# A change to a kernel

A Trainium2 kernel in raw Bass. Each change is traced through the code before it is run; then its result is given, and at the end why.

## The inputs

From the reference program:

~~~python
D_MODEL = 1024
BATCH = 1
SEQ = 1024
DEPTH = 1
DEC_BATCH = 8
DEC_SEQ = 1
PAST_LEN = 8192
PAGE_SIZE = 128
D_POOL = D_MODEL // 2
D_MLSTM = D_MODEL - D_POOL
POOL_WINDOWS = (2, 4, 8, 16)
POOL_GROUPS = len(POOL_WINDOWS)
POOL_GC = D_POOL // POOL_GROUPS
POOL_BUF = max(POOL_WINDOWS) - 1
NH = 4
DH = D_MLSTM // NH
MLSTM_CHUNK = 64
D_FF = 4 * D_MODEL
IN_DIM = D_POOL + 4 * D_MLSTM + 2 * NH
ALPHA = (2.0 * DEPTH) ** 0.25
BETA = (8.0 * DEPTH) ** -0.25
LN_EPS = 1e-5
kernel_name = "hymba_pool_mlstm_deepnorm_step"
_drawn_inputs = setup_inputs
def setup_inputs(seed: int = 0) -> dict:
    key = jax.random.key(seed)
    ks = jax.random.split(key, 24)
    nrm = jax.random.normal
    f32 = jnp.float32
    x_prompt = nrm(ks[0], (BATCH, SEQ, D_MODEL), f32)
    x_sample = nrm(ks[1], (DEC_BATCH, DEC_SEQ, D_MODEL), f32)
    state_pool = nrm(ks[2], (DEPTH, DEC_BATCH, POOL_BUF, D_POOL), f32)
    state_C = 0.5 * nrm(ks[3], (DEPTH, DEC_BATCH, NH, DH, DH), f32)
    state_n = 0.5 * nrm(ks[4], (DEPTH, DEC_BATCH, NH, DH), f32)
    state_m = nrm(ks[5], (DEPTH, DEC_BATCH, NH), f32)
    w_in = nrm(ks[6], (DEPTH, D_MODEL, IN_DIM), f32) * D_MODEL ** -0.5
    i_bias = 0.1 * nrm(ks[7], (DEPTH, NH), f32)
    f_bias = jnp.broadcast_to(jnp.linspace(3.0, 6.0, NH, dtype=f32), (DEPTH, NH)) + 0.1 * nrm(ks[8], (DEPTH, NH), f32)
    b_gate = jnp.concatenate([i_bias, f_bias], axis=-1)
    w_pool = nrm(ks[9], (DEPTH, POOL_GROUPS, POOL_GC, POOL_GC), f32) * POOL_GC ** -0.5
    pool_scale = 1.0 + 0.02 * nrm(ks[10], (DEPTH, D_POOL), f32)
    w_out = nrm(ks[11], (DEPTH, D_MODEL, D_MODEL), f32) * (D_MODEL ** -0.5) * BETA
    ln1_g = 1.0 + 0.02 * nrm(ks[12], (DEPTH, D_MODEL), f32)
    ln1_b = 0.02 * nrm(ks[13], (DEPTH, D_MODEL), f32)
    w_ff1 = nrm(ks[14], (DEPTH, D_MODEL, D_FF), f32) * D_MODEL ** -0.5
    b_ff1 = 0.02 * nrm(ks[15], (DEPTH, D_FF), f32)
    w_ff2 = nrm(ks[16], (DEPTH, D_FF, D_MODEL), f32) * (D_FF ** -0.5) * BETA
    b_ff2 = 0.02 * nrm(ks[17], (DEPTH, D_MODEL), f32)
    ln2_g = 1.0 + 0.02 * nrm(ks[18], (DEPTH, D_MODEL), f32)
    ln2_b = 0.02 * nrm(ks[19], (DEPTH, D_MODEL), f32)
    return {"x_prompt": x_prompt, "x_sample": x_sample,
            "state_pool": state_pool, "state_C": state_C, "state_n": state_n, "state_m": state_m,
            "w_in": w_in, "b_gate": b_gate, "w_pool": w_pool, "pool_scale": pool_scale,
            "w_out": w_out, "ln1_g": ln1_g, "ln1_b": ln1_b, "w_ff1": w_ff1, "b_ff1": b_ff1,
            "w_ff2": w_ff2, "b_ff2": b_ff2, "ln2_g": ln2_g, "ln2_b": ln2_b}
def setup_inputs(seed=0):
    import zlib
    import numpy as np
    out = dict(_drawn_inputs(seed))
    spreads = {}
    factors = {'pool_scale': 21.752,
     'ln1_g': 2.777,
     'b_ff1': 4.704,
     'b_ff2': 18.593,
     'ln2_g': 8.333,
     'ln2_b': 8.223,
     'ln1_b': 6.832}
    for name, (base, spread) in spreads.items():
        noise = np.random.default_rng([zlib.crc32(name.encode()), seed]).standard_normal(out[name].shape)
        drawn = base * np.exp(spread * noise) if base else spread * noise
        out[name] = jnp.asarray(drawn.astype(out[name].dtype))
    for name, factor in factors.items():
        out[name] = (out[name] * factor).astype(out[name].dtype)
    return out
~~~

## The kernel

This version passes the check below. Parts that the changes do not touch are left out, as marked.

~~~python
from contextlib import ExitStack
import concourse.bass as bass
from concourse import mybir
F32, F32R = mybir.dt.float32, mybir.dt.float32r
ACT = mybir.ActivationFunctionType
ALU = mybir.AluOpType
AX = mybir.AxisListType
P = 128
SEQ, NS = 1024, 8
D = 1024
KC = D // P
NT = SEQ + NS
NBLK = 3
BLK = NT // NBLK
NH, DH = 4, 128
WINDOWS = (2, 4, 8, 16)
NBUF = max(WINDOWS) - 1
# ... lines 18 to 21 left out
HALF = NT // 2
# ... lines 23 to 27 left out
UW = 256
ALPHA = 2.0 ** 0.25
EPS = 1e-5
TILES = [(BLK * b + P * j, min(P, BLK - P * j)) for b in range(NBLK) for j in range(3)]
PROJ = [("A", 0), ("B", 0), ("A", 1), ("B", 1), ("A", 2), ("B", 2), ("A", 3), ("B", 3), ("U", 1), ("U", 0)]
U_OUT = 1 + len(PROJ)
SU0, SU1 = 3, 9
NPP = 8
U_FFN = U_OUT + NBLK * (D // UW)
# ... lines 37 to 43 stand in the diff
    with ctx:
        base = (nc.sbuf_base + 63) // 64 * 64
        R = {}
        def at(name, shape, off, dt=F32):
            size = 4
            for s in shape[1:]:
                size *= s
            R[name] = off + size
            return nc.alloc_sbuf_tensor_at(name, shape, dt, offset=base + off)
        XROW = NT * 4
        o_xh, o_xl, o_r1 = 0, KC * XROW, 2 * KC * XROW
        o_r2 = 3 * KC * XROW
        o_raw = 4 * KC * XROW
# ... lines 57 to 59 left out
        XH = at("x_hi", [P, KC, NT], o_xh, F32R)
        XL = at("x_lo", [P, KC, NT], o_xl, F32R)
        Y = at("y_acc", [P, KC, NT], o_r1)
        RAW = at("w_raw", [P, 2, KC * UW], o_raw)
        WH = at("w_hi", [P, 2, KC * UW], o_wh, F32R)
        WL = at("w_lo", [P, 2, KC * UW], o_wl, F32R)
# ... lines 66 to 77 left out
        SH = [at(f"s_hi{q}", [P, 4, 4 * P], o_raw + SLOT * q + 14336, F32R) for q in range(2)]
# ... lines 79 to 88 left out
        SPN = at("state_pool_nat", [P, 4 * P], o_r2 + 3 * XROW + 16384)
        CN = at("const_nat", [P, P], o_r2 + 3 * XROW + 16384 + 2048)
        SPT = at("state_pool_T", [P, 4, NS, NBUF], o_r2 + 4096)
        row = lambda name, ch: at(name, [P, NT], o_r1 + ch * XROW)
        RC = row("gate_rows", 0)
        TI, TF, TBS = row("row_i", 1), row("row_f", 2), row("row_b", 3)
# ... lines 95 to 106 left out
        WSUM = put("win_state", [P, 4, NS])
# ... lines 108 to 126 left out
        CST = put("const_T", [P, 92])
# ... lines 128 to 130 left out
        o_ring = R["t4_place_b"] - 4 * P * 8
        WS = at("w_sum", [P, 2, KC * UW], o_wl)
        RL = at("w_raw_lo", [P, 2, KC * UW], o_raw, F32R)
        o_t3 = o_r2 + 6 * XROW
        def t_rows(name, rows, off):
            return at(name, [P, rows, BLK], off), at(name + "_r", [P, rows, BLK], off, F32R)
        TY, TYR = t_rows("t_rows", 12, o_r1)
        TR, TRR = t_rows("t_rows_b", 6, o_t3)
        TW, TWR = t_rows("t_rows_c", 3, R["win_a"] - 4 * (8 + NT))
        TB4, TB4R = t_rows("t_rows_d", 2, o_ring)
# ... lines 141 to 146 stand in the diff
        RP = at("state_qC", [P, P], R["probs"] - 1024)
        HC = at("h_blk", [P, 2, 4, BLK], o_fa + 4096)
        HT = at("h_unit", [P, 2, NT], o_fa)
        TMP = at("up_tmp", [P, 2, HALF], o_fa + 2 * XROW)
        TU = at("t_out", [P, 2, HALF], o_fa + 2 * XROW + 2 * HALF * 4)
# ... lines 152 to 163 left out
        two = [ctx.enter_context(nc.psum_tensor(f"bank{i}", [P, 2, 512], F32)) for i in range(4)]
        bank = [two[i // 2][:, i % 2, :] for i in range(8)]
        PA, PC, PD = [two[2], two[0]], two[3], two[1]
        B_, S_, T_, D_, N_ = bank[3:8]
        def sem(name):
            return ctx.enter_context(nc.semaphore(name))
        raw_in = [sem("raw_in0"), sem("raw_in1")]
        hi_done, lo_done = sem("hi_done"), sem("lo_done")
        gemm_done, gemm_read = sem("gemm_done"), sem("gemm_read")
        x_in = [sem(f"x_in{t}") for t in range(len(TILES))]
        small_in, bias_in, consts = sem("small_in"), sem("bias_in"), sem("consts")
        xT_ready, x_hi, x_lo = sem("xT_ready"), sem("x_hi_done"), sem("x_lo_done")
        stT_ready, stT_read = sem("stT_ready"), sem("stT_read")
        act_row, dve_row = sem("act_row"), sem("dve_row")
        colT, colT_read = sem("colT"), sem("colT_read")
        pool_step, smp_kept, wsum_ready = sem("pool_step"), sem("smp_kept"), sem("wsum_ready")
        s_ready, kvT_ready = sem("s_ready"), sem("kvT_ready")
        rows_out, bc_in = sem("rows_out"), [sem(f"bc_in{x}") for x in range(2)]
        dC_ready, num_ready = sem("dC_ready"), sem("num_ready")
        E_ready, Em_ready, v_ready = sem("E_ready"), sem("Em_ready"), sem("v_ready")
        hn_ready, P_ready, kw_ready, qi_ready = sem("hn_ready"), sem("P_ready"), sem("kw_ready"), sem("qi_ready")
        C_ready, den_ready, r_ready, y_ready = sem("C_ready"), sem("den_ready"), sem("r_ready"), sem("y_ready")
        ncol_ready, state_out = sem("ncol_ready"), sem("state_out")
# ... lines 187 to 193 stand in the diff
        kvs_T, kvs_read = sem("kvs_T"), sem("kvs_read")
        C_new, c_out = sem("C_new"), sem("c_out")
        pooled, mixed, mixed_read = sem("pooled"), sem("mixed"), sem("mixed_read")
        nat_T, nat_read, nat_out, outs = sem("nat_T"), sem("nat_read"), sem("nat_out"), sem("outs")
# ... lines 198 to 224 left out
        def wslot(t, s):
            return t[:, (s + 1) % 2, :].rearrange("p (k n) -> p k n", k=KC)
        def gslot(t):
            return t[:, 1, 0:KC * GATE_ROWS].rearrange("p (k n) -> p k n", k=KC)
# ... lines 229 to 290 left out
        def t_part(x, lo, k0, k1, raw=False):
# ... lines 292 to 310 left out
        def blk(b):
            return slice(BLK * b, BLK * (b + 1))
        w_in_v = a["w_in"][0].rearrange("(k p) n -> p k n", p=P)
# ... lines 314 to 316 left out
        hs_v = nc.dram_tensor("h_first", (FG // P, P, NT), F32, kind="Internal").ap().rearrange("c p n -> p c n")
        ops_v = nc.dram_tensor("h_ops", (NOP, NSU, P, HALF), F32, kind="Internal").ap().rearrange("x u p n -> x p u n")
        w2q_v = w2_v[:, 4:32, :].rearrange("p (u e) n -> p u e n", e=2)
        W2R, W2L, W2H = [DR[0], DR[5]], [DL[0], DL[5]], [DL[1], DL[3]]
        G1, B1, B2, PS, BF = 0, 8, 16, 24, 28
        n0T = CST[:, 60:92].rearrange("p (b h) -> p h b", h=NH)
        pr, sa = slice(0, SEQ), slice(SEQ, NT)
# ... lines 324 to 330 stand in the diff
        RAW_AT.append(raw_count[U_FFN % 2] + 16)
        def ffn_raw(i):
            return raw_count[(U_FFN + i) % 2] + 16 * (i // 2 + 1)
        def token_dma(eng, tile, dram_p, dram_s, t, to_sbuf, s):
# ... lines 335 to 346 left out
        def pair(p):
            h, j = p // PAIRS, p % PAIRS
            return h, j, slice(2 * P * j, 2 * P * (j + 1))
        def gap_pair(u, i):
# ... lines 351 to 357 stand in the diff
        L2_BANK = (6, 0, 6, 0, 6, 0, 6, 0, 4)
        LN2_EARLY = {9: 0, 11: 1, 13: 2, 17: 3, 19: 4, 21: 5}
        @block.sync
        def _(sp):
            for t in range(3):
                token_dma(sp, XNAT[0:TILES[t][1], t, :], a["x_prompt"], a["x_sample"], t, True, x_in[t])
            with nc.allow_non_contiguous_dma(reason="eight gate columns"):
                sp.dma_start(wslot(RAW, 0)[:, :, 0:2 * NH], w_in_v[:, :, 2560:2568]).then_inc(raw_in[0], 16)
            for t in range(3, len(TILES)):
                token_dma(sp, XNAT[0:TILES[t][1], t, :], a["x_prompt"], a["x_sample"], t, True, x_in[t])
# ... lines 368 to 376 left out
            def block1(t, x):
                return t[:, 0:4, blk(1)].bitcast(F32), b12_d[x]
            for u in range(1, U_OUT):
                kind, j = PROJ[u - 1]
                if u == SU0 - 1:
                    sp.wait_ge(x_lo, 2 * len(TILES))
                    for x, t in enumerate((XH, XL)):
                        sb, dr = block1(t, x)
                        sp.dma_start(dr, sb).then_inc(b12_out, 16)
                if by_seven(u - 2):
                    sp.wait_ge(gemm_done, outputs_to(u - 2))
                elif u >= 2:
                    sp.wait_ge(lo_done, u - 1)
                slot = wslot(RAW, u)
# ... lines 391 to 399 stand in the diff
                    sp.wait_ge(b12_out, 48)
                    sp.wait_ge(ps_done, NPP * (SU1 - 1 - SU0) + 5)
                    for x, t in enumerate((XH, XL)):
                        sb, dr = block1(t, x)
                        sp.dma_start(sb, dr).then_inc(b12_in, 16)
            for u in range(U_OUT, U_FFN):
                j = (u - U_OUT) % (D // UW)
                sp.wait_ge(lo_done, u - 1)
                sp.dma_start(wslot(RAW, u), w_out_v[:, :, UW * j:UW * (j + 1)]).then_inc(raw_in[u % 2], 16)
            for i in range(NCL):
                s = U_FFN + i
                sp.wait_ge(lo_done, s - 1)
                sp.dma_start(wslot(RAW, s), w1_v[:, :, UW * i:UW * (i + 1)]).then_inc(raw_in[s % 2], 16)
# ... lines 413 to 443 left out
            sp.wait_ge(lo_done, U_FFN + 2)
            load_unit(0, 0)
            for b in range(NBLK):
                sp.wait_ge(sq_c, 4 * (b + 1))
                sp.dma_start(hs_v[:, 0:4, blk(b)], HC[:, b % 2, :, :]).then_inc(hc_out[b % 2], 16)
            sp.wait_ge(gemm_done, N_OUT + 12)
# ... lines 450 to 477 left out
            for t in range(1, NOP * len(GROUPS)):
# ... lines 479 to 500 left out
                elif i in (5, 6) and not more:
                    cs = slice(HALF * (i - 5), HALF * (i - 4))
# ... lines 503 to 505 left out
                    sp.dma_start(HR[:, :, cs], hs_v[:, :, cs]).then_inc(h_in[i - 5], 16)
# ... lines 507 to 521 left out
        def _(pool):
# ... lines 523 to 530 left out
            for name, n in (("ln1_g", 8), ("ln1_b", 8), ("b_ff2", 8), ("pool_scale", 4), ("b_ff1", 32)):
                pool.dma_start(CN[r:r + n, :], a[name][0].rearrange("(n p) -> n p", p=P)).then_inc(small_in, 16)
                r += n
            pool.dma_start(CN[r:r + 32, :], a["state_n"][0].rearrange("b h d -> (b h) d")).then_inc(small_in, 16)
# ... lines 535 to 538 left out
            pool.wait_ge(xT_ready, 2 * len(TILES) - 1)
            pool.dma_start(SPN[0:NS * NBUF, :], a["state_pool"][0].rearrange("b r c -> (b r) c")).then_inc(small_in, 16)
            pool.wait_ge(xT_ready, 2 * len(TILES))
# ... lines 542 to 545 left out
            pool.dma_start(a["pool_s"][0, :, 0:NBUF - 1, :], a["state_pool"][0, :, 1:NBUF, :]).then_inc(outs, 16)
            def keep(h, js):
                for j in js:
                    pool.wait_ge(gemm_read, N_GATE + 12 * h + (4, 6, 10)[j])
# ... lines 550 to 558 left out
            pool.wait_ge(dve_row, ROW_NEGM)
# ... lines 560 to 563 left out
            pool.wait_ge(dve_row, ROW_Z)
# ... lines 565 to 567 left out
            for h in range(NH):
# ... lines 569 to 586 left out
                if h == NH - 2:
                    pool.wait_ge(num_ready, PAIRS * (NH - 1))
                    pool.wait_ge(gemm_done, outputs_to(SU1 - 1))
                    pool.dma_start(WP[:, :, :], a["w_pool"][0].rearrange("g c d -> c g d")).then_inc(small_in, 16)
# ... lines 591 to 593 left out
            pool.dma_start(a["pool_p"][0, 0, :, :], UN[0:NBUF, :]).then_inc(nat_out, 16)
            pool.dma_start(a["pool_s"][0, :, NBUF - 1, :], UN[NBUF:NBUF + NS, :]).then_inc(nat_out, 16)
            pool.wait_ge(nat_read, 2)
            for h in range(NH):
                pool.dma_start(a["n_s"][0, :, h, :], NN[NS * h:NS * (h + 1), :]).then_inc(nat_out, 16)
# ... lines 599 to 631 left out
        def _(act):
            A = nc.scalar.activation
            def split_hi(u):
                act.wait_ge(raw_in[u % 2], RAW_AT[u])
                if u >= 2:
                    act.wait_ge(gemm_done, outputs_to(u - 2))
                if u == 0:
                    act.wait_ge(dve_row, ROW_PAD)
                    A(gslot(WH)[:, :, 0:NH], wslot(RAW, 0)[:, :, 0:NH], ACT.Copy)
                    A(gslot(WH)[:, :, 32:32 + NH], wslot(RAW, 0)[:, :, NH:2 * NH], ACT.Copy).then_inc(hi_done, 1)
                else:
                    A(WH[:, (u + 1) % 2, :], RAW[:, (u + 1) % 2, :], ACT.Copy).then_inc(hi_done, 1)
            act.wait_ge(consts, 2)
            A(SMALL[:, 3:4], ONES[:, 0:1], ACT.Copy)
            for s in range(2 * len(TILES)):
                t0, n = TILES[s // 2]
                act.wait_ge(xT_ready, s + 1)
                A(XH[:, 4 * (s % 2):4 * (s % 2) + 4, t0:t0 + n],
# ... lines 650 to 666 stand in the diff
                n = N_GATE + 6 * (u - 1) + i
                act.wait_ge(gemm_done, n + 1)
                src = bank[n % 3][:, 0:BLK]
                if kind == "U":
                    A(Y[:, UCH[u, f], blk(b)], src, ACT.Copy).then_inc(gemm_read, 1)
                elif kind == "A":
                    if j >= 2 and i == 0:
                        act.wait_ge(smp_kept, 3 * (j - 1))
                    A(QKV[j % 2][:, f, blk(b)], src, ACT.Copy, scale=(DH ** -0.5 if f else 1.0)).then_inc(gemm_read, 1)
                elif f == 0:
# ... lines 677 to 689 stand in the diff
            act.wait_ge(dve_row, ROW_Z)
            act.wait_ge(consts, 4)
            A(RC[32:32 + NH, :], TZ[0:NH, :], ACT.Exp).then_inc(act_row, 1)
            A(RC[96:96 + NH, :], TM[0:NH, :], ACT.Exp, scale=-1.0).then_inc(act_row, 1)
            act.wait_ge(dve_row, ROW_W)
# ... lines 695 to 714 left out
            def ps_hi_12(v):
                act.wait_ge(raw_in[v % 2], RAW_AT[v])
                act.wait_ge(gemm_done, outputs_to(v - 2))
                A(by_k(place(WH, v, 0, 2)), wslot(RAW, v)[:, :, 0:P], ACT.Copy).then_inc(ps_hi, 1)
            def ps_hi_34(v):
                act.wait_ge(ps_sum, at_su(v)(4, 2))
                A(place(WH, v, 2, 2), place(WS, v, 0, 2), ACT.Copy).then_inc(hi_done, 1)
# ... lines 722 to 726 left out
            def seven(u):
# ... lines 728 to 731 left out
                def copy(f, b, src, func=ACT.Copy):
                    A(ps_out(u, f, b), src[:, 0:BLK], func, scale=k_scale if f else 1.0).then_inc(gemm_read, 1)
# ... lines 734 to 746 left out
                A(place(WH, u, 0), place(WS, u, 3), ACT.Copy).then_inc(ps_hi, 1)
# ... lines 748 to 750 left out
                A(place(WH, u, 2), place(WS, u, 2), ACT.Copy).then_inc(ps_hi, 1)
# ... lines 752 to 754 left out
                A(by_k(place(WH, u, 3)), quarter(u, 2), ACT.Copy).then_inc(ps_hi, 1)
                act.wait_ge(gemm_done, n0 + 1)
                copy(0, 2, bank[3])
                A(by_k(place(WH, u, 1)), quarter(u, 3), ACT.Copy).then_inc(ps_hi, 1)
# ... lines 759 to 768 left out
                act.wait_ge(gemm_done, n0 + 6)
# ... lines 770 to 779 left out
            def t_hi_parts(i):
# ... lines 781 to 788 left out
                elif i == 5:
                    act.wait_ge(tx_sum, N_TSUM[1])
                    A(XH[:, 0:4, blk(1)], XLS[:, 0:4, blk(1)], ACT.Copy).then_inc(tx_hi, 1)
            for u in range(1, U_OUT):
# ... lines 793 to 800 left out
                for i in range(3 if u == 1 else 0, 6):
# ... lines 802 to 810 left out
                    if u == 9 and i == 2:
                        act.wait_ge(kvs_T, 1)
                        A(SN[0:32, :, :], B_[0:32, 0:384].rearrange("p (i n) -> p i n", i=3), ACT.Copy).then_inc(kvs_read, 1)
            def cat_hi_part(b, heads):
# ... lines 815 to 821 left out
                A(XH[:, ks, blk(b)], Y[:, ks, blk(b)], ACT.Copy).then_inc(cat_hi, 1)
            for i, g in enumerate((3, 2, 1, 0)):
                for b in range(NBLK):
                    act.wait_ge(mixed, 3 * i + b + 1)
                    A(Y[:, g, blk(b)], bank[b][:, 0:BLK], ACT.Copy, scale=CST[:, PS + g:PS + g + 1]).then_inc(mixed_read, 1)
# ... lines 827 to 829 left out
            def ffn_hi(i):
                s = U_FFN + i
                act.wait_ge(raw_in[s % 2], ffn_raw(i))
                act.wait_ge(gemm_done, outputs_to(s - 2))
                A(WH[:, (s + 1) % 2, :], RAW[:, (s + 1) % 2, :], ACT.Copy).then_inc(hi_done, 1)
            def mix_evac(u, f):
                b, j = (u - U_OUT) // 4, (u - U_OUT) % 4
                n = N_PROJ + 2 * (u - U_OUT) + f
                act.wait_ge(gemm_done, n + 1)
                if f == 0 and j == 0:
                    act.wait_ge(cat_lo, 2 * b + 2)
                A(Y[:, 2 * j + f, blk(b)], bank[n % 3][:, 0:BLK], ACT.Copy).then_inc(gemm_read, 1)
# ... lines 842 to 845 left out
            def x1_T(t):
                t0, n = TILES[t]
                act.wait_ge(nT_ready, t + 1)
                for f in range(KC):
                    A(Y[:, f, t0:t0 + n], (T_, D_)[f // 4][:, P * (f % 4):P * (f % 4) + n], ACT.Identity,
                      scale=CST[:, G1 + f:G1 + f + 1], bias=CST[:, B1 + f:B1 + f + 1]).then_inc(xv_ready, 1)
                act.wait_ge(xv_ready, KC * (t + 1))
                A(XH[:, :, t0:t0 + n], Y[:, :, t0:t0 + n], ACT.Copy).then_inc(x1_hi, 1)
            for u in range(U_OUT, U_FFN):
                b, j = (u - U_OUT) // 4, (u - U_OUT) % 4
                mix_evac(u, 0)
                if u == U_OUT:
                    act.wait_ge(nat_T, 1)
                    A(UN[0:NBUF + NS, :], B_[0:NBUF + NS, :], ACT.Copy).then_inc(nat_read, 1)
# ... lines 860 to 872 left out
            def hidden(i):
                n, c, b = N_OUT + i, i % 4, i // 4
                act.wait_ge(gemm_done, n + 1)
                if i == 8:
                    act.wait_ge(hc_out[0], 16)
                A(HC[:, b % 2, c, :], bank[n % 3][:, 0:BLK], ACT.Relu, bias=CST[:, BF + c:BF + c + 1]).then_inc(gemm_read, 1)
                act.wait_ge(gemm_read, n + 1)
# ... lines 880 to 886 left out
            def up_unit(j, r, last=False):
                n, m = at_unit(j, r), at_unit(j, r + 1)
                A(SMALL[:, 4 + 2 * r:6 + 2 * r], CST[:, bass.ds(j * 4 + (BF + 2 * NCL + 2 * r), 2)], ACT.Copy).then_inc(bf_ready, 1)
# ... lines 890 to 914 left out
                A(HT[:, 1, HALF:NT], HT[:, 1, HALF:NT], ACT.Relu, bias=SMALL[:, 5 + 2 * r:6 + 2 * r]).then_inc(relu_22, 1)
                act.wait_ge(relu_22, n(1, 1))
                A(HT[:, 1, HALF:NT], HT[:, 1, HALF:NT], ACT.Square).then_inc(sq_22, 1)
# ... lines 918 to 941 left out
            def h_hi_part(t):
# ... lines 943 to 945 left out
                A(h_slot(t, XH), h_slot(t, XLS), ACT.Copy).then_inc(dh_hi, 1)
# ... lines 947 to 971 left out
            A(XH[:, 0:4, HALF:NT], XLS[:, 0:4, HALF:NT], ACT.Copy).then_inc(t_hi, 1)
# ... lines 973 to 1005 left out
            for x in range(2):
                cs = slice(HALF * x, HALF * (x + 1))
                act.wait_ge(h_in[x], 16)
                A(HH[:, :, cs], HR[:, :, cs], ACT.Copy).then_inc(h_hi, 1)
# ... lines 1010 to 1021 left out
            def l2_scaled(t):
# ... lines 1023 to 1026 left out
                for half in range(2):
                    A(OUT[t % 3][0:n, 512 * half:512 * (half + 1)], bank[L2_BANK[t] + half][0:n, :], ACT.Copy,
# ... lines 1029 to 1035 left out
            l2_root(8)
        @block.vector
        def _(dve):
            V = nc.vector
            stt = V.scalar_tensor_tensor
# ... lines 1041 to 1049 stand in the diff
                    V.tensor_tensor(WL[:, q, :], RAW[:, q, :], WH[:, q, :].bitcast(F32), ALU.subtract).then_inc(lo_done, 1)
            row_n = [0]
            def row(ins, value=None):
                row_n[0] += 1
                ins.then_inc(dve_row, 1)
# ... lines 1055 to 1061 stand in the diff
                V.memset(INV[:, j:j + 1], 1.0 / (j + 1))
            row(V.memset(INV[:, NBUF - 1:NBUF], 1.0 / NBUF), ROW_INV)
            for s in range(2 * len(TILES)):
                t0, n = TILES[s // 2]
                ks = slice(4 * (s % 2), 4 * (s % 2) + 4)
                dve.wait_ge(x_hi, s + 1)
                V.tensor_tensor(XL[:, ks, t0:t0 + n],
                                bank[3 + s % 4][:, :].rearrange("p (k n) -> p k n", k=4)[:, :, 0:n],
# ... lines 1070 to 1079 stand in the diff
            row(stt(TF[0:NH, :], TF[0:NH, :], 0.0, TZ[0:NH, :], ALU.min, ALU.subtract))
            dve.wait_ge(consts, 5)
            dve.wait_ge(bias_in, 16 * 3)
            after_rows()
            V.tensor_tensor_scan(TBS[0:NH, pr], TN[0:NH, pr], TF[0:NH, pr], 0.0, ALU.mult, ALU.add)
            V.tensor_tensor_scan(TM[0:NH, pr], TF[0:NH, pr], TI[0:NH, pr], 0.0, ALU.add, ALU.max)
            row(V.tensor_tensor(SMALL[0:NH, 16:24], TF[0:NH, sa], SMALL[0:NH, 8:16], ALU.add))
            after_rows()
            row(V.tensor_tensor(TM[0:NH, sa], SMALL[0:NH, 16:24], TI[0:NH, sa], ALU.max))
            after_rows()
            V.tensor_copy(SMALL[0:NH, 40:49], TM[0:NH, SEQ - 1:NT])
            V.memset(SMALL[0:NH, 24:25], 0.0)
            row(V.tensor_copy(SMALL[0:NH, 25:32], chunks(TM)[:, 0:NCH - 1, P - 1]), ROW_M)
            row(V.tensor_tensor(TN[0:NH, pr], TBS[0:NH, pr], TM[0:NH, pr], ALU.subtract), ROW_NEGM)
            after_rows()
            V.tensor_tensor(chunks(TZ), chunks(TN), SMALL[0:NH, 24:32].rearrange("h (c o) -> h c o", o=1)
                            .to_broadcast([NH, NCH, P]), ALU.add)
            row(V.tensor_tensor(TZ[0:NH, sa], SMALL[0:NH, 16:24], TM[0:NH, sa], ALU.subtract), ROW_Z)
            row(V.tensor_tensor(RC[0:NH, pr], TI[0:NH, pr], TBS[0:NH, pr], ALU.subtract), ROW_A)
            after_rows()
# ... lines 1100 to 1105 stand in the diff
            for i, (g, src) in enumerate(((1, last_of_chunk), (1, of_samples), (2, of_samples), (3, of_samples))):
                onehot = IDN[:, 32 * g:32 * g + NH].rearrange("p (h o) -> p h o", o=1).to_broadcast([P, NH, NS])
                ins = V.tensor_tensor(ST[:, i, :, :], src.to_broadcast([P, NH, NS]), onehot, ALU.mult)
            row(ins, ROW_RX)
            def gate_columns():
# ... lines 1111 to 1117 left out
            def gate_h(p):
                h, j, cs = pair(p)
                dve.wait_ge(s_ready, p + 2)
                V.tensor_tensor(Y[:, 4 + h, cs], S_[:, 256:512], Y[:, 4 + h, cs], ALU.mult).then_inc(y_ready, 1)
            def att1(p):
                h, j, cs = pair(p)
# ... lines 1124 to 1168 left out
            def window(g, n_out):
                w = WINDOWS[g]
                u = Y[:, g, :]
                dve.wait_ge(gemm_read, n_out)
# ... lines 1173 to 1207 left out
            def ps_sums(v):
                n = at_su(v)
                dve.wait_ge(raw_in[v % 2], RAW_AT[v])
                dve.wait_ge(gemm_done, outputs_to(v - 2))
# ... lines 1212 to 1224 left out
            def ps_lo_34(v):
                dve.wait_ge(hi_done, v + 1)
                V.tensor_tensor(place(WL, v, 0, 2), place(WS, v, 0, 2), place(WH, v, 2, 2).bitcast(F32),
                                ALU.subtract).then_inc(lo_done, 1)
            def ps_lo_sum(u, c, x, hi):
                dve.wait_ge(ps_hi, at_su(u)(5, c))
                V.tensor_tensor(place(WL, u, x), place(WS, u, x), place(WH, u, hi).bitcast(F32), ALU.subtract).then_inc(ps_lo, 1)
            def ps_lo_raw(u, c, x, hi):
                dve.wait_ge(ps_hi, at_su(u)(5, c))
                lo = wslot(RL, u)[:, 4 * (x % 2):4 * (x % 2) + 4, P * (x // 2):P * (x // 2 + 1)]
                V.tensor_tensor(lo, quarter(u, x), by_k(place(WH, u, hi)).bitcast(F32), ALU.subtract).then_inc(ps_lo, 1)
            def ps_add(u, c, f, b, product, copied, src):
                kind, j = PROJ[u - 1]
                dve.wait_ge(ps_done, at_su(u)(NPP, product))
                dve.wait_ge(gemm_read, N_GATE + 6 * (u - 1) + copied)
# ... lines 1240 to 1243 left out
                stt(y, src[:, 0:BLK], DH ** -0.5 if kind == "A" and f else 1.0, y, ALU.mult, ALU.add).then_inc(ps_added, 1)
# ... lines 1245 to 1278 left out
            def t_sums(i):
# ... lines 1280 to 1300 left out
                elif i == 4:
                    dve.wait_ge(gemm_done, N_GATE + 6 * (SU0 - 2) + 4)
# ... lines 1303 to 1307 left out
                elif i == 5:
# ... lines 1309 to 1313 left out
                    V.tensor_tensor(XL[:, 0:4, blk(1)], XLS[:, 0:4, blk(1)], x_at(0, 0, 1), ALU.subtract).then_inc(tx_lo, 1)
            for u in range(1, U_OUT):
                if u > 1 and prep_gap(u) is None:
                    split_lo(u + 1)
                if u == 2:
# ... lines 1319 to 1321 left out
                    dve.wait_ge(wsum_ready, 4)
# ... lines 1323 to 1328 left out
                if u == 9:
# ... lines 1330 to 1334 left out
                    dve.wait_ge(gemm_done, outputs_to(SU1 - 1))
# ... lines 1336 to 1404 left out
            def ln1_a(t):
# ... lines 1406 to 1410 left out
                for half in range(2):
                    cs = slice(512 * half, 512 * (half + 1))
# ... lines 1413 to 1481 left out
            def up_unit(j, r, last=False):
# ... lines 1483 to 1507 left out
                V.tensor_tensor(halves(HT[:, 0, HALF:NT]), halves(TMP[:, 1, :]), pair_sum(PD), ALU.add).then_inc(up_added, 1)
# ... lines 1509 to 1566 left out
            def h_lo_part(t):
                dve.wait_ge(dh_hi, t + 1)
                V.tensor_tensor(h_slot(t, XL), h_slot(t, XLS), h_slot(t, XH).bitcast(F32), ALU.subtract).then_inc(dh_lo, 1)
# ... lines 1570 to 1620 left out
            def last_h_lo(x):
                cs = slice(HALF * x, HALF * (x + 1))
                dve.wait_ge(h_hi, x + 1)
                V.tensor_tensor(HL[:, :, cs], HR[:, :, cs], HH[:, :, cs].bitcast(F32), ALU.subtract).then_inc(h_lo, 1)
            def add_down(m):
# ... lines 1626 to 1633 left out
                stt(y, z, CST[:, B2 + o:B2 + o + 1], y, ALU.add, ALU.add).then_inc(down_read, 1)
# ... lines 1635 to 1664 left out
            dve.wait_ge(xv_ready, KC * len(TILES))
# ... lines 1666 to 1676 left out
            dve.wait_ge(gemm_done, N_OUT + 12)
            V.tensor_tensor(XLS[:, 0:4, HALF:NT], x12, x11, ALU.subtract).then_inc(t_sum, 1)
# ... lines 1679 to 1758 left out
        def _(pe):
            def mm(out, lhsT, rhs, start=True, stop=True):
                return nc.tensor.matmul(out, lhsT, rhs, start=start, stop=stop, skip_group_check=True)
            def tr(out, in_):
                n = in_.shape[0]
                return nc.tensor.transpose(out, in_, IDN[0:n, 0:n])
            def split_product(out, w_hi, w_lo, x_hi_, x_lo_, ks, before=None):
                for i, k in enumerate(ks):
                    if before:
                        before(k)
                    mm(out, w_hi(k), x_hi_(k), i == 0, False)
                    mm(out, w_hi(k), x_lo_(k), False, False)
                    last = mm(out, w_lo(k), x_hi_(k), False, i == len(ks) - 1)
                return last
            def x_tiles(t0, t1):
                for s in range(2 * t0, 2 * t1):
                    t, half = s // 2, s % 2
                    n = TILES[t][1]
                    if half == 0:
                        pe.wait_ge(x_in[t], 32 if t == len(TILES) - 1 else 16)
                    if s >= 4:
                        pe.wait_ge(x_lo, s - 3)
                    for k in range(4):
                        last = tr(bank[3 + s % 4][:, P * k:P * k + n],
                                  XNAT[0:n, t, P * (4 * half + k):P * (4 * half + k + 1)])
# ... lines 1784 to 1791 stand in the diff
                    mm(N_[:, 0:P], IDN[:, :], IDN[:, :])
            keep_busy(8)
            for t in range(5):
                x_tiles(t, t + 1)
# ... lines 1796 to 1810 stand in the diff
                return split_product(bank[n % 3][:, 0:BLK], lambda k: wslot(WH, u)[:, k, cs], lambda k: wslot(WL, u)[:, k, cs],
                                     lambda k: XH[:, k, blk(b)], lambda k: XL[:, k, blk(b)], ks, before)
            def att1(p):
                if p:
# ... lines 1815 to 1818 left out
                    for i in range(2):
                        last = tr(S_[:, 256 + P * i:256 + P * (i + 1)], HN[:, i, :])
# ... lines 1821 to 1824 left out
                h, j, cs = pair(p)
# ... lines 1826 to 1859 left out
            def seven(u):
                n, n0 = at_su(u), N_GATE + 6 * (u - 1)
                first = u == SU0
                hi = lambda x: lambda k: place(WH, u, x)[:, P * k:P * (k + 1)]
# ... lines 1864 to 1879 left out
                if first:
                    pe.wait_ge(gemm_read, n0 - 1)
                product(1, hi(1), raw_lo(1), x_of(1, 0), True, True).then_inc(ps_done, 1)
                pe.wait_ge(gemm_read, n0 - 1)
                product(0, hi(0), raw_lo(0), x_of(0, 0), True, False).then_inc(ps_done, 1)
# ... lines 1885 to 1887 left out
                pe.wait_ge(gemm_read, n0)
                product(3, hi(0), raw_lo(0), x_of(0, 2), True, False).then_inc(ps_done, 1)
                pe.wait_ge(lo_done, u + 1)
                pe.wait_ge(gemm_read, n0 + 1)
                if first:
                    pe.wait_ge(tx_lo, T_LO0 + 2)
                product(0, hi(2), sum_lo(0), t_of(2), False, False).then_inc(ps_done, 1)
                part(1)
                if first:
                    pe.wait_ge(tx_lo, T_LO0 + N_THI[1] - T_HI0)
                product(2, hi(3), sum_lo(1), x_of(0, 1), True, False).then_inc(ps_done, 1)
                product(3, hi(1), raw_lo(1), x_of(1, 2), False, True).then_inc(gemm_done, 1)
                part(2)
                pe.wait_ge(ps_lo, n(5, 2))
                pe.wait_ge(gemm_read, n0 + 2)
                product(0, hi(0), sum_lo(3), t_of(3), False, False).then_inc(ps_done, 1)
                pe.wait_ge(ps_lo, n(5, 3))
                pe.wait_ge(gemm_read, n0 + 3)
                product(2, hi(2), sum_lo(2), x_of(1, 1), False, True).then_inc(ps_done, 1)
                part(3)
                pe.wait_ge(ps_lo, n(5, 4))
                pe.wait_ge(gemm_read, n0 + 4)
                product(3, hi(3), raw_lo(2), x_of(0, 2), True, False)
                pe.wait_ge(ps_lo, n(5, 5))
                pe.wait_ge(ps_added, n(3, 2))
                product(0, hi(1), raw_lo(3), t_of(4), False, True).then_inc(ps_done, 1)
                part(4)
                product(3, hi(1), raw_lo(3), x_of(1, 2), False, True).then_inc(gemm_done, 5)
                part(5)
            for u in range(1, U_OUT):
                if u == 3:
                    pe.wait_ge(colT_read, 3)
                    pe.wait_ge(consts, 3)
# ... lines 1921 to 1929 stand in the diff
                            pe.wait_ge(gemm_read, n - 1)
                            pe.wait_ge(ps_added, 3 * (SU1 - SU0))
# ... lines 1932 to 1937 stand in the diff
                        for x in range(2):
                            for c in range(4):
                                last = tr((T_, D_)[x][:, P * c:P * (c + 1)], RC[:, P * (4 * x + c):P * (4 * x + c + 1)])
                            last.then_inc(colT, 1)
                        mm(N_[:, 0:P], ONES[:, :], ST[:, 0:4, :, :].rearrange("p a h b -> p (a h b)")).then_inc(colT, 1)
# ... lines 1943 to 1945 left out
                    if u == 9 and i == 1:
                        pe.wait_ge(smp_n, 1)
                        for x, rows in enumerate((ST[:, 2, :, :], SM[:, 1, :, :], ST[:, 8, :, :])):
                            last = tr(B_[0:32, P * x:P * (x + 1)], rows.rearrange("p x y -> p (x y)"))
                        last.then_inc(kvs_T, 1)
            pe.wait_ge(small_in, 16 * 8)
            for i, g in enumerate((3, 2, 1, 0)):
                pe.wait_ge(pooled, i + 1)
                for b in range(NBLK):
                    if i == 0:
                        pe.wait_ge(gemm_read, N_PROJ - 2 + b)
                    else:
                        pe.wait_ge(mixed_read, 3 * (i - 1) + b + 1)
                    mm(bank[b][:, 0:BLK], WP[:, g, :], Y[:, g, blk(b)]).then_inc(mixed, 1)
                if i == 0:
                    att1(NPAIR)
            def mix_T(t):
                t0, n = TILES[t]
                pe.wait_ge(gemm_read, N_PROJ + KC * (t // 3 + 1))
# ... lines 1965 to 1971 left out
            def norm_T(t):
                t0, n = TILES[t]
                pe.wait_ge(ln_norm, t + 1)
                if t:
                    pe.wait_ge(xv_ready, KC * t)
# ... lines 1977 to 1979 left out
            for u in range(U_OUT, U_FFN):
                b, j = (u - U_OUT) // 4, (u - U_OUT) % 4
                pe.wait_ge(lo_done, u + 1)
# ... lines 1983 to 1985 left out
                for f in range(2):
# ... lines 1987 to 1989 left out
                    unit_product(u, f, b, n, (4, 5, 6, 7, 0, 1, 2, 3),
                                 operands if j == f == 0 else None).then_inc(gemm_done, 1)
                    if b == 0:
                        if u == U_OUT and f == 0:
# ... lines 1994 to 1998 left out
                            tr(D_[0:36, 0:P], NO[:, :]).then_inc(nat_T, 1)
                    else:
                        t = 3 * (b - 1) + j
                        if (b, j, f) == (1, 0, 1):
                            pe.wait_ge(qC_ready, 4)
                            mm(N_[:, 264:296], RP[:, :], ROWSEL[:, :, :].rearrange("p b h -> p (b h)")).then_inc(kvs_T, 1)
# ... lines 2005 to 2009 left out
            def classical(i):
                b, s, f = i // 4, U_FFN + i % 4 // 2, i % 2
                n, cs = N_OUT + i, slice(P * f, P * (f + 1))
                if i in (0, 2):
                    pe.wait_ge(lo_done, s + 1)
                if i % 4 == 0:
                    pe.wait_ge(x1_lo, 3 * (b + 1))
                pe.wait_ge(gemm_read, n - 2)
                split_product(bank[n % 3][:, 0:BLK], lambda k: wslot(WH, s)[:, k, cs], lambda k: wslot(WL, s)[:, k, cs],
                              lambda k: XH[:, k, blk(b)], lambda k: XL[:, k, blk(b)], range(KC)).then_inc(gemm_done, 1)
# ... lines 2020 to 2030 left out
            def up_unit(j, r, first=False):
                n = at_unit(j, r)
                hi = lambda x: lambda k: SH[r][:, x, P * k:P * (k + 1)]
# ... lines 2034 to 2047 left out
                if first and r == 0:
                    pe.wait_ge(gemm_read, N_OUT + 12)
# ... lines 2050 to 2064 left out
            def down_op(t):
# ... lines 2066 to 2069 left out
                for m in range(4):
                    cs = slice(P * m, P * (m + 1))
# ... lines 2072 to 2087 left out
            def down_step(after):
                for m in range(24):
                    b, p, o = m // 8, m % 8 // 4, m % 4
                    cs = slice(P * o, P * (o + 1))
# ... lines 2092 to 2100 left out
                    split_product(bank[3 + (m + 1) % 3][:, 0:BLK], lambda k: W2H[p][:, k, cs], lambda k: W2L[p][:, k, cs],
                                  lambda k: HH[:, k, blk(b)], lambda k: HL[:, k, blk(b)], range(FG // P)).then_inc(down_done, 1)
# ... lines 2103 to 2106 left out
            def sum_T(t):
                t0, n = TILES[t]
                pe.wait_ge(down_read, 3 + KC * (t // 3 + 1))
# ... lines 2110 to 2149 left out
~~~

## The check

Each version is built for the chip and then run in the instruction-level simulator with its race detector on. The run must end, and the outputs must be finite and agree with the reference within bounds. A version can fail by a data race, a semaphore race, a deadlock, NaN or inf, wrong values, a read of memory that it has not written, or a refusal by the build. The simulator fills memory that was never written with NaN and refuses most reads of bytes that still belong to an earlier tile.

## Change 1, to the kernel above

~~~diff
--- before.py
+++ after.py
@@ -37,7 +37,7 @@
 N_GATE = NBLK
 N_PROJ = N_GATE + 6 * len(PROJ)
 N_OUT = N_PROJ + NBLK * KC
-GATE_ROWS = 36
+GATE_ROWS = 100
 PAIRS = NCH // 2
 def build_layer(nc, a):
     ctx = ExitStack()
@@ -141,6 +141,7 @@
         TP, TPR = t_rows("t_row_e", 1, R["w_pool_sb"] - 4 * 4 * P)
         T_HI = {2: [(TYR, 0, 4, 0)], 3: [(TYR, 8, 4, 0)], 4: [(TRR, 4, 2, 0), (TB4R, 0, 2, 2)]}
         T_LO = {2: [(TYR, TY, 4, 4, 0)], 3: [(TRR, TR, 0, 4, 0)], 4: [(TWR, TW, 0, 3, 0), (TPR, TP, 0, 1, 3)]}
+        GL = at("gate_low", [P, 2, NT], R["rows_bc"] - 8192)
         SN = at("sample_rows_nat", [P, 3, P], o_ring)
         VS = at("state_v", [P, P], R["decay"] - 1024)
         QKS = at("state_qk", [P, 2, 32], R["decay"] - 512)
@@ -187,7 +188,7 @@
         ps_sum, ps_hi, ps_lo = sem("ps_sum"), sem("ps_hi"), sem("ps_lo")
         ps_done, ps_added = sem("ps_done"), sem("ps_added")
         tx_sum, tx_hi, tx_lo, b12_out, b12_in = dve_row, act_row, wsum_ready, x_in[0], x_in[1]
-        T_SUM0, T_HI0, T_LO0 = 11, 6, 4
+        T_SUM0, T_HI0, T_LO0 = 13, 6, 4
         c_in, prod_ready = sem("c_in"), sem("prod_ready")
         sn_out, qk_in, vs_in, qC_ready = sem("sn_out"), sem("qk_in"), sem("vs_in"), sem("qC_ready")
         smp, smp_y, smp_n = sem("smp_step"), sem("smp_y"), sem("smp_n")
@@ -324,7 +325,7 @@
         raw_count = [0, 0]
         RAW_AT = []
         for u in range(U_FFN):
-            raw_count[u % 2] += 32 if 1 <= u <= 8 else 16
+            raw_count[u % 2] += 32 if 2 <= u <= 8 else 16
             RAW_AT.append(raw_count[u % 2])
         def outputs_to(u):
             return N_GATE + 6 * u if u < U_OUT else N_PROJ + 2 * (u - U_OUT + 1)
@@ -351,7 +352,7 @@
             gap = 6 * (u - 3) + i
             return (gap % 3, gap // 3) if gap >= 0 else (None, None)
         UCH = {(9, 0): 3, (9, 1): 2, (10, 0): 1, (10, 1): 0}
-        ROW_PAD, ROW_INV, ROW_M, ROW_NEGM, ROW_Z, ROW_A, ROW_W, ROW_RX = 1, 2, 6, 7, 8, 9, 10, 11
+        ROW_PAD, ROW_INV, ROW_GATES, ROW_M, ROW_NEGM, ROW_Z, ROW_A, ROW_W, ROW_RX = 1, 2, 4, 8, 9, 10, 11, 12, 13
         NPAIR = NH * PAIRS
         CAT_PARTS = {(0, 0): (1, True), (0, 1): (1, False), (0, 2): (2, False), (1, 0): (2, True)}
         LN1_LAST = {1: ((0, 7),), 2: ((1, 6),), 3: ((0, 8),), 4: ((1, 7),), 5: ((1, 8),)}
@@ -391,9 +392,12 @@
                 if kind == "U":
                     sp.dma_start(slot, w_in_v[:, :, UW * j:UW * (j + 1)]).then_inc(raw_in[u % 2], 16)
                 else:
+                    if u == 1:
+                        sp.wait_ge(xT_ready, 6)
                     for s in range(2):
                         c = 512 + 512 * s + DH * j + (1024 if kind == "B" else 0)
-                        sp.dma_start(slot[:, :, P * s:P * (s + 1)], w_in_v[:, :, c:c + P]).then_inc(raw_in[u % 2], 16)
+                        sp.dma_start(slot[:, :, P * s:P * (s + 1)], w_in_v[:, :, c:c + P])\
+                            .then_inc(x_in[2] if (u, s) == (1, 0) else raw_in[u % 2], 16)
                 if u >= 3:
                     load_rows(u - 3)
                 if u == SU1:
@@ -650,17 +654,26 @@
                   bank[3 + s % 4][:, :].rearrange("p (k n) -> p k n", k=4)[:, :, 0:n], ACT.Copy).then_inc(x_hi, 1)
                 if s == 5:
                     split_hi(0)
-            split_hi(1)
+            def first_unit_hi(f):
+                act.wait_ge((x_in[2], raw_in[1])[f], (32, RAW_AT[1])[f])
+                A(wslot(WH, 1)[:, :, P * f:P * (f + 1)], wslot(RAW, 1)[:, :, P * f:P * (f + 1)], ACT.Copy)\
+                    .then_inc((x_hi, hi_done)[f], 1)
+            first_unit_hi(0)
             act.wait_ge(bias_in, 16 * 3)
             for b in range(NBLK):
                 act.wait_ge(gemm_done, b + 1)
+                A(GL[0:NH, 0, blk(b)], bank[b][64:64 + NH, 0:BLK], ACT.Copy)
+                A(GL[0:NH, 1, blk(b)], bank[b][96:96 + NH, 0:BLK], ACT.Copy)
                 A(TI[0:NH, blk(b)], bank[b][0:NH, 0:BLK], ACT.Identity, bias=SMALL[0:NH, 0:1])
                 A(TF[0:NH, blk(b)], bank[b][32:32 + NH, 0:BLK], ACT.Identity, bias=SMALL[0:NH, 1:2]).then_inc(gemm_read, 1)
-            act.wait_ge(stT_ready, 1)
-            A(CST[:, :], B_[:, 0:92], ACT.Copy).then_inc(stT_read, 1)
-            act.wait_ge(stT_ready, 2)
-            A(SPT[:, :, :, :].rearrange("p g b r -> p g (b r)"),
-              S_[:, :].rearrange("p (g n) -> p g n", g=4)[:, :, 0:NS * NBUF], ACT.Copy).then_inc(stT_read, 1)
+                if b == 1:
+                    first_unit_hi(1)
+            def constants():
+                act.wait_ge(stT_ready, 1)
+                A(CST[:, :], B_[:, 0:92], ACT.Copy).then_inc(stT_read, 1)
+                act.wait_ge(stT_ready, 2)
+                A(SPT[:, :, :, :].rearrange("p g b r -> p g (b r)"),
+                  S_[:, :].rearrange("p (g n) -> p g n", g=4)[:, :, 0:NS * NBUF], ACT.Copy).then_inc(stT_read, 1)
             def evac(u, i):
                 kind, j = PROJ[u - 1]
                 f, b = i // 3, chain_block(u, i)
@@ -677,13 +690,14 @@
                     A(QKV[j % 2][:, 2, blk(b)], src, ACT.Copy).then_inc(gemm_read, 1)
                 else:
                     A(Y[:, 4 + j, blk(b)], src, ACT.Sigmoid).then_inc(gemm_read, 1)
-            act.wait_ge(gemm_read, NBLK)
+            act.wait_ge(dve_row, ROW_GATES)
             A(TZ[0:NH, :], TF[0:NH, :], ACT.Abs).then_inc(act_row, 1)
             act.wait_ge(act_row, 1)
             A(TM[0:NH, :], TZ[0:NH, :], ACT.Exp, scale=-1.0).then_inc(act_row, 1)
             act.wait_ge(act_row, 2)
             A(TZ[0:NH, :], TM[0:NH, :], ACT.Ln, bias=1.0).then_inc(act_row, 1)
             evac(1, 0)
+            constants()
             evac(1, 1)
             split_hi(2)
             evac(1, 2)
@@ -1041,9 +1055,9 @@
             def split_lo(u):
                 dve.wait_ge(hi_done, u + 1)
                 if u == 0:
-                    raw, hi, lo = wslot(RAW, 0), gslot(WH).bitcast(F32), gslot(WL)
-                    V.tensor_tensor(lo[:, :, 0:NH], raw[:, :, 0:NH], hi[:, :, 0:NH], ALU.subtract)
-                    V.tensor_tensor(lo[:, :, 32:32 + NH], raw[:, :, NH:2 * NH], hi[:, :, 32:32 + NH],
+                    raw, hi, lo = wslot(RAW, 0), gslot(WH).bitcast(F32), gslot(WH)
+                    V.tensor_tensor(lo[:, :, 64:64 + NH], raw[:, :, 0:NH], hi[:, :, 0:NH], ALU.subtract)
+                    V.tensor_tensor(lo[:, :, 96:96 + NH], raw[:, :, NH:2 * NH], hi[:, :, 32:32 + NH],
                                     ALU.subtract).then_inc(lo_done, 1)
                 else:
                     q = (u + 1) % 2
@@ -1055,7 +1069,6 @@
                 assert value in (None, row_n[0]), (value, row_n[0])
             def after_rows():
                 dve.wait_ge(dve_row, row_n[0])
-            V.memset(WL[:, 1, 0:KC * GATE_ROWS].bitcast(F32), 0.0)
             row(V.memset(WH[:, 1, 0:KC * GATE_ROWS].bitcast(F32), 0.0), ROW_PAD)
             after_rows()
             for j in range(NBUF - 1):
@@ -1070,10 +1083,16 @@
                                 XH[:, ks, t0:t0 + n].bitcast(F32), ALU.subtract).then_inc(x_lo, 1)
                 if s == 5:
                     split_lo(0)
-            split_lo(1)
-            dve.wait_ge(stT_read, 2)
-            for g, w in enumerate(WINDOWS):
-                V.tensor_reduce(WSUM[:, g, :], SPT[:, g, :, NBUF - (w - 1):NBUF], AX.X, ALU.add).then_inc(wsum_ready, 1)
+            def first_unit_lo(f):
+                dve.wait_ge((x_hi, hi_done)[f], (2 * len(TILES) + 1, 2)[f])
+                cs = slice(P * f, P * (f + 1))
+                V.tensor_tensor(wslot(WL, 1)[:, :, cs], wslot(RAW, 1)[:, :, cs], wslot(WH, 1)[:, :, cs].bitcast(F32),
+                                ALU.subtract).then_inc((x_lo, lo_done)[f], 1)
+            first_unit_lo(0)
+            first_unit_lo(1)
+            dve.wait_ge(gemm_read, NBLK)
+            row(V.tensor_tensor(TF[0:NH, :], TF[0:NH, :], GL[0:NH, 1, :], ALU.add))
+            row(V.tensor_tensor(TI[0:NH, :], TI[0:NH, :], GL[0:NH, 0, :], ALU.add), ROW_GATES)
             def chunks(t):
                 return t[0:NH, pr].rearrange("h (c t) -> h c t", t=P)
             dve.wait_ge(act_row, 3)
@@ -1100,6 +1119,9 @@
             V.tensor_tensor(chunks(TBS), chunks(RC), chunks(TN)[:, :, P - 1:P].to_broadcast([NH, NCH, P]), ALU.add)
             row(V.tensor_tensor(TBS[0:NH, sa], TI[0:NH, sa], TM[0:NH, sa], ALU.subtract), ROW_W)
             split_lo(2)
+            dve.wait_ge(stT_read, 2)
+            for g, w in enumerate(WINDOWS):
+                V.tensor_reduce(WSUM[:, g, :], SPT[:, g, :, NBUF - (w - 1):NBUF], AX.X, ALU.add).then_inc(wsum_ready, 1)
             dve.wait_ge(act_row, 6)
             last_of_chunk = RC[:, pr].rearrange("p (o c t) -> p o c t", o=1, t=P)[:, :, :, P - 1]
             of_samples = RC[:, sa].rearrange("p (o c) -> p o c", o=1)
@@ -1784,8 +1806,10 @@
                     last.then_inc(xT_ready, 1)
             def gates(b):
                 pe.wait_ge(x_lo, 6 * b + 6)
-                split_product(bank[b][0:GATE_ROWS, 0:BLK], lambda k: gslot(WH)[:, k, :], lambda k: gslot(WL)[:, k, :],
-                              lambda k: XH[:, k, blk(b)], lambda k: XL[:, k, blk(b)], range(KC)).then_inc(gemm_done, 1)
+                for k in range(KC):
+                    mm(bank[b][0:GATE_ROWS, 0:BLK], gslot(WH)[:, k, :], XH[:, k, blk(b)], k == 0, False)
+                    last = mm(bank[b][0:GATE_ROWS, 0:BLK], gslot(WH)[:, k, :], XL[:, k, blk(b)], False, k == KC - 1)
+                last.then_inc(gemm_done, 1)
             pe.wait_ge(consts, 1)
             def keep_busy(n):
                 for _ in range(n):
@@ -1796,15 +1820,16 @@
                 keep_busy(2 if t < 4 else 0)
             pe.wait_ge(lo_done, 1)
             gates(0)
-            x_tiles(5, 9)
+            x_tiles(5, 7)
             gates(1)
+            x_tiles(7, 9)
             gates(2)
-            pe.wait_ge(small_in, 16 * 7)
-            pe.wait_ge(x_lo, 2 * len(TILES))
-            tr(B_[:, 0:92], CN[0:92, :]).then_inc(stT_ready, 1)
-            for g in range(4):
-                last = tr(S_[:, P * g:P * g + NS * NBUF], SPN[0:NS * NBUF, P * g:P * (g + 1)])
-            last.then_inc(stT_ready, 1)
+            def constants():
+                pe.wait_ge(small_in, 16 * 7)
+                tr(B_[:, 0:92], CN[0:92, :]).then_inc(stT_ready, 1)
+                for g in range(4):
+                    last = tr(S_[:, P * g:P * g + NS * NBUF], SPN[0:NS * NBUF, P * g:P * (g + 1)])
+                last.then_inc(stT_ready, 1)
             def unit_product(u, f, b, n, ks=range(KC), before=None):
                 pe.wait_ge(gemm_read, n - 2)
                 cs = slice(P * f, P * (f + 1))
@@ -1921,9 +1946,14 @@
                 if by_seven(u):
                     seven(u)
                     continue
-                pe.wait_ge(lo_done, u + 1)
+                if u == 1:
+                    pe.wait_ge(x_lo, 2 * len(TILES) + 1)
+                else:
+                    pe.wait_ge(lo_done, u + 1)
                 for i in range(6):
                     n = N_GATE + 6 * (u - 1) + i
+                    if (u, i) == (1, 3):
+                        pe.wait_ge(lo_done, 2)
                     f = UCH[u, i // 3] % 2 if u >= 9 else i // 3
                     if u == SU1:
                         if i == 0:
@@ -1932,6 +1962,8 @@
                         elif i == 1:
                             pe.wait_ge(b12_in, 48)
                     unit_product(u, f, chain_block(u, i), n).then_inc(gemm_done, 1)
+                    if u == 1 and i == 0:
+                        constants()
                     if u == 2 and i == 1:
                         pe.wait_ge(dve_row, ROW_RX)
                         pe.wait_ge(stT_read, 2)
~~~

### Trace

**Step 1. The hunks in order.**
- `GATE_ROWS` goes 36→100: shapes of `gslot` and of the gate output rows.
- `GL` is a new tensor `[P, 2, NT]` at `R["rows_bc"] - 8192`.
- `T_SUM0` goes 11→13, an offset on `dve_row`.
- `raw_count`: unit 1 counts 16, not 32.
- `ROW_GATES` is 4, and later row numbers rise by 2.
- SP, unit 1: waits `xT_ready` 6, and the first half increments `x_in[2]`.
- ACT: `split_hi(1)` becomes two `first_unit_hi` halves, `GL` copies are added, and the CST/SPT copies move behind `evac(1, 0)`.
- ACT: `Abs` waits on `ROW_GATES`.
- DVE `split_lo(0)`: low gate weights go to columns 64 and 96 of WH.
- DVE: the WL memset is dropped.
- DVE: `first_unit_lo`, two adds into TF and TI, and the WSUM reduces leave their early place.
- DVE: the WSUM reduces reappear after `split_lo(2)`.
- PE: `gates` uses 2 products per k, the x tiles are reordered, `constants()` moves after product (1,0), and unit 1 waits on `x_lo` 19, then `lo_done` 2.

**Step 2. Gate product.** `gslot` takes 8*100 = 800 elements of the 2048 in slot 1. The memset of WH covers all 800, and ACT waits on `ROW_PAD`. Columns 0:4 and 32:36 hold hi, 64:68 and 96:100 hold lo. Every column meets `XH` and `XL` over 8 k, with start at k = 0 and stop at k = 7. Row 0 plus row 64 is (hi+lo)(xhi+xlo), the full product. The output has 100 partitions by 344 fp32 columns, inside one bank. ACT starts its reads at partitions 64 and 96, quadrant starts. WL slot 1 has no reader until unit 2, whose `split_lo(2)` writes it. The arithmetic holds.

**Step 3. Row counts.** PAD 1, INV 2, the TF add 3, the TI add 4 = `ROW_GATES`. Each later constant, M through RX, rises by two, and `T_SUM0` follows to 13. DVE waits `gemm_read` 3 before the adds, so all `GL`, TI and TF copies are finished. `Abs` waits for 4; DVE's next TF read waits `act_row` 3, which follows that wait. The Trainium skill's VectorE page says DRAIN does not secure a same-engine read after write; this chain supplies the semaphore.

**Step 4. Can the second increment of `x_in[2]` meet the wrong wait?** PE waits `x_in[2]` 16 for tile 2 before producing `xT_ready` 5 and 6. SP issues the new DMA after `xT_ready` 6, so the 16-wait has passed; ACT wants 32. The other half alone raises `raw_in[1]` to 16 = `RAW_AT[1]`. Unit 3 then makes 48. The counts agree.

**Step 5. Is there a cycle?** ACT finishes 18 `x_hi`, then the first half makes 19. DVE waits 19 and gives `x_lo` 19. ACT's second half needs `gemm_done` 2, which is `gates(1)`, needing `x_lo` 12; tiles 5 and 6 are transposed before it, so s reaches 13. `gates(2)` needs 18. PE unit 1 needs 19, then `lo_done` 2 at i = 3. ACT in `constants` needs `stT_ready`, which PE gives after product (1,0); that product needs `gemm_read` 1. No cycle appears.

**Step 6. PSUM of `constants`.** It writes banks 3 and 4, where the x tiles lay. The removed wait `x_lo` 18 is covered by 19 at unit 1. `T_` and `D_` are used at (2,1) behind `stT_read` 2. The products of units 1 and 2 run in banks 0 to 2. This is ordered.

**Step 7. `GL` bytes.** 2*1032*4 = 8256, so it runs 64 bytes past the end of `rows_bc`, in partitions 0 to 3. What follows `rows_bc` stands in left-out lines, so nothing can be charged.

**Step 8. What did the early WSUM place guarantee?** Old DVE order: `stT_read` 2, four reduces of `SPT`, then the rows. ACT's later `act.wait_ge(dve_row, ROW_Z)` therefore also meant that `SPT` had been read. ACT evacuates (1,0), (1,1) and (1,2) before that wait, and (1,3) onward after it, by `range(3 if u == 1 else 0, 6)`.

New DVE order: ROW_Z, ROW_A, ROW_W, `split_lo(2)`, then the reduces. ROW_Z and ROW_W no longer cover them. `wsum_ready` 4 is waited on by DVE at u = 2; no printed ACT line waits for it before (1,3).

**Step 9. Do the evacuations reuse `SPT`'s bytes?** `SPT` is at `o_r2 + 4096`, 1920 bytes, to 6016. Region r2 is 8 rows of 4128 bytes. `o_t3 = o_r2 + 6 * XROW` starts the t rows at row 6, leaving exactly six rows, the size of `QKV[0..1]` with three rows each. QKV's address is left out, so this is inference from the layout. With `QKV[0]` at `o_r2`, f = 0 ends at 4128 and touches only r = 0..7 of `SPT[g=0, b=0]`; the reduce for window 2 reads r = 14 only, so (1,2) misses what that reduce reads. Evacuation (1,3), f = 1, block 0, writes bytes 4128..5504, which every other reduce reads.

After ROW_W, ACT has the printed row exponentials and then (1,3), which needs `gemm_done` 7 only. PE gets there through `lo_done` 2 and `gemm_read`, neither tied to WSUM. DVE at that time is in `split_lo(2)`, 2048 elements of fp32, before its reduces. Nothing printed orders ACT's write behind DVE's read.

**Step 10. Remaining places.** RAW slot 0 for unit 3 waits `lo_done` 2, the later of two DVE halves on a FIFO engine. WH slot 1 for unit 2 waits `gemm_done` 3. Both close.

**Step 11. Weighing.** Counts, banks and arithmetic hold. The likeliest failure is the lost order between the WSUM reads of `SPT` and the evacuation (1,3) into the same r2 bytes, a data race. It rests on an inferred address and on the absence of a wait in left-out ACT lines, so a pass remains quite possible. The unresolved 64-byte overrun of `GL` ranks second.

Verdict before the run: it fails with a data race (chance of passing: 46 in 100).

### Result

The version passed the check. It also gave the right result on a Trainium2 chip.

## Why change 1 passed

A near version failed with a semaphore race:

~~~text
SemaphoreRace: PE (I-4287) waits for semaphore $108 x_in2 >= 16, which can be met by SP (I-176) (incremented it to 16) and also by SP (I-185) (incremented it to 32): on hardware the wait may pass after either.
~~~

From that version to this one:

~~~diff
--- before.py
+++ after.py
@@ -393,4 +393,6 @@
                     sp.dma_start(slot, w_in_v[:, :, UW * j:UW * (j + 1)]).then_inc(raw_in[u % 2], 16)
                 else:
+                    if u == 1:
+                        sp.wait_ge(xT_ready, 6)
                     for s in range(2):
                         c = 512 + 512 * s + DH * j + (1024 if kind == "B" else 0)
~~~

The easiest place to break is the reuse of `x_in[2]`. Tile 2's load raises it to 16, and PE waits for 16 before transposing tile 2. The first half of unit 1's weights now also increments it, and ACT waits for 32.

Two DMAs in flight on one semaphore let either one fill the count. The Trainium skill's DMA page says so and asks for one semaphore per in-flight slot. The checker's message states the same for this pair: PE's wait for `x_in2 >= 16` "can be met by" SP's increment to 16 and SP's increment to 32. That near version lacked only these lines:

`if u == 1:` / `sp.wait_ge(xT_ready, 6)`

With them, SP issues the weight DMA after six increments of `xT_ready`. Tile 2 gives the fifth and sixth (s = 4 and 5), and their transposes follow PE's `x_in[2]` wait in its program. The 16-wait has therefore passed, on tile 2's load alone, before the second DMA starts. ACT's 32 then needs both loads complete.

The wait makes no cycle: SP has already issued all tile loads and the gate columns when it reaches it. The version passed the simulator and gave the right result on a chip.

The trace in hindsight. Step 4 closed the real risk correctly. Step 9 misled the verdict: "QKV's address is left out, so this is inference from the layout", yet step 11 made that inference the likeliest failure. The printed code gives `SPT` at `o_r2 + 4096` but never places `QKV`, so no overlap was shown; step 7 had rightly declined to charge an unseen neighbour, and step 9 needed the same treatment. The pass shows only that no such race was detected; whether the address or a left-out wait protects it is not settled by the printed lines.

Step 9 also miscounts. Each group of `SPT` takes 8*15*4 = 480 bytes, so the last group spans bytes 5536 to 6016. A write to 4128..5504 would miss window 16 and could reach reads of windows 2, 4 and 8, so "every other reduce reads" is false. It also places the printed row exponentials after ROW_W: both stand between ACT's waits for `ROW_Z` and `ROW_W`, and the lines right after the `ROW_W` wait are left out.

Step 7's 64-byte overrun is arithmetically right, but no run showed harm from it.

To carry over. When a DMA is put on a semaphore that an earlier DMA already uses, check that its issuing queue first waits for something that follows the earlier threshold's wait in the waiter's program, or for the increments that this wait counts. A supposed overlap with a buffer whose address is not printed should not carry the verdict.
